# A change to a kernel

A Trainium2 kernel in raw Bass. Each change is traced through the code before it is run; then its result is given, and at the end why.

## The inputs

From the reference program:

~~~python
D_MODEL = 1024
BATCH = 1
SEQ = 256
DEPTH = 2
QBLK = 128
NORM_EPS = 1e-6
ROPE_BASE = 10000.0
MAX_POS_OFFSET = 4096
A_HEADS = 8
A_HEAD_DIM = 64
IDX_HEADS = 4
IDX_DIM = 64
DSA_TOPK = 256
A_WIDTH = A_HEADS * A_HEAD_DIM
B_HEADS = 4
B_QK_DIM = 64
B_V_DIM = 128
RET_CHUNK = 128
B_WIDTH = B_HEADS * B_V_DIM
C_HEADS = 4
C_QK_DIM = 64
C_V_DIM = 128
C_WIDTH = C_HEADS * C_V_DIM
D_HEADS = 8
D_NOPE_DIM = 64
D_ROPE_DIM = 32
D_V_DIM = 64
D_Q_LORA = 256
D_KV_LORA = 128
D_WIDTH = D_HEADS * D_V_DIM
EVEN_MIX_WIDTH = A_WIDTH + B_WIDTH
ODD_MIX_WIDTH = C_WIDTH + D_WIDTH
EVEN_WIDTHS = (A_WIDTH, A_WIDTH, A_WIDTH, A_WIDTH,
               IDX_HEADS * IDX_DIM, IDX_DIM, IDX_HEADS,
               B_HEADS * B_QK_DIM, B_HEADS * B_QK_DIM,
               B_WIDTH, B_WIDTH)
ODD_WIDTHS = (C_HEADS * 2 * C_QK_DIM, C_HEADS * 2 * C_QK_DIM,
              C_WIDTH, C_WIDTH,
              D_Q_LORA, D_KV_LORA, D_ROPE_DIM, D_WIDTH)
EVEN_IN = sum(EVEN_WIDTHS)
N_MEM = 256
def setup_inputs(seed=0):
    out = dict(first_inputs(seed))
    for name, value in second_inputs(seed + 1).items():
        if name != "x":
            out[name + "_2"] = value
    return out
def setup_inputs(seed=0):
    import zlib
    import numpy as np
    out = dict(_drawn_inputs(seed))
    spreads = {}
    factors = {'diff_subln': 4.51,
     'mla_q_norm': 8.0,
     'mla_kv_norm': 8.0,
     'a_cmp_pe_k_2': 8.0,
     'a_cmp_pe_v_2': 8.0,
     'b_w_mem_kv_2': 2.913,
     'ffn_conv_b_2': 8.0}
    for name, (base, spread) in spreads.items():
        noise = np.random.default_rng([zlib.crc32(name.encode()), seed]).standard_normal(out[name].shape)
        drawn = base * np.exp(spread * noise) if base else spread * noise
        out[name] = jnp.asarray(drawn.astype(out[name].dtype))
    for name, factor in factors.items():
        out[name] = (out[name] * factor).astype(out[name].dtype)
    return out
~~~

## The kernel

This version passes the check below. Parts that the changes do not touch are left out, as marked.

~~~python
import math
from contextlib import ExitStack
import numpy as np
import concourse.bass as bass
from concourse import mybir
F = mybir.dt.float32
R = mybir.dt.float32r
I32 = mybir.dt.int32
ALU = mybir.AluOpType
ACT = mybir.ActivationFunctionType
AX = mybir.AxisListType.X
P = 128
T = 256
# ... lines 14 to 27 left out
def stream_plan():
# ... lines 29 to 74 left out
    tiles("o_k", o, span(512, 512))
# ... lines 76 to 157 left out
class Tally:
# ... lines 159 to 162 left out
    def mark(self, topic, key, by):
        n = self.count.get(topic, 0) + by
# ... lines 165 to 173 left out
class Engine:
# ... lines 175 to 180 left out
    def wait_ge(self, topic, *key):
        t = self.tally
        if t.sems is None:
            return
        v = t.at[topic, key] if key else t.count.get(topic, 0)
        if v > self.seen.get(topic, 0):
            self.i.wait_ge(t.sems[topic], v)
            self.seen[topic] = v
    def sig(self, topic, *key, by=1):
        self.tally.mark(topic, key, by)
        return (self.tally.sems[topic] if self.tally.sems else None), by
    def fill(self, bank, *emptied_by):
        for step in self.emptied.get(bank, ()):
            self.wait_ge(*step)
        self.emptied[bank] = emptied_by
class Group:
    def __init__(self, g, kind, q, sides, W, h0, n, at, z=0):
        self.g, self.kind, self.q, self.sides, self.W, self.h0, self.n, self.at, self.z = g, kind, q, sides, W, h0, n, at, z
        self.nb = W // P
        self.turned = sides[0:1] if kind == "diff" else sides
        self.m = self.l = self.banks = self.slots = self.pts = self.out = None
        self.turn_banks = None
        self.slots_before = self.pts_before = None
    def column(self, side, c):
        if self.kind == "diff":
            return len(self.sides[0]) * side + c
        if self.kind == "nsa":
            h, z = self.sides[side][c]
            return 2 * (h - self.h0) + z
        return self.sides[side][c] - self.h0
def build(nc, inp, out_dram):
    with ExitStack() as ctx:
        _build(nc, ctx, inp, out_dram, stream_plan()[0])
def _build(nc, ctx, inp, out_dram, plan):
    def sb(name, shape, dt=F):
        return ctx.enter_context(nc.sbuf_tensor(name, shape, dt))
    raw = sb("raw", [P, NRAW, UNIT])
    whi = sb("whi", [P, NSPLIT, UNIT], R)
    wlo = sb("wlo", [P, NSPLIT, UNIT], R)
    x = sb("x", [P, 2, DM])
    rows = sb("rows", [P, 2, DM])
    thi = sb("thi", [P, 8, T], R)
    tlo = sb("tlo", [P, 8, T], R)
    r2 = sb("r2", [P, 2048], R)
    vecs = sb("vecs", [P, 2, DM])
    sm = sb("sm", [P, 6, 512])
    pt = sb("pt", [P, 4, 512])
    kmT = sb("kmT", [P, 2, 2, T])
    vm = sb("vm", [P, 2, 2, T])
    tb = sb("tb", [P, 12 * T])
    stat = sb("stat", [P, 1024])
    ident = sb("ident", [P, P])
    scaled = sb("scaled", [P, P])
    tri = sb("tri", [P, T])
    relb = sb("relb", [32, 12])
    cols = sb("cols", [P, 4])
    cmpmask = sb("cmpmask", [P, 2, 15])
    conv = sb("conv", [P, 2, 22, 4])
    w2 = sb("w2", [P, 2, 192])
    peT = sb("peT", [P, 2, 16])
    lamb = sb("lamb", [P, 256])
    small = sb("small", [P, 512])
    bc = sb("bc", [P, 512])
    nhalf = sb("nhalf", [P, 8])
# ... lines 245 to 251 stand in the diff
    hotrev = sm[0:32, 5, 0:384]
    ipos, fpos = small[:, 0:256].bitcast(I32), small[:, 256:512]
    csr = small[:, 0:256]
    subln, qkvn = bc[:, 0:128], bc[:, 128:512]
    bl = arena[0:12, AW - 384:AW]
    lamp = lamb[:, :].rearrange("p (a b n) -> p a b n", a=2, b=2)
    half = [slice(0, 512), slice(512, 1024)]
    ghi = r2[:, 0:1024].rearrange("p (s n) -> p s n", s=2)
    glo = r2[:, 1024:2048].rearrange("p (s n) -> p s n", s=2)
    l2hi = r2[:, 0:768].rearrange("p (k n) -> p k n", k=3)
    l2lo = r2[:, 768:1536].rearrange("p (k n) -> p k n", k=3)
    r2hi = r2[:, 0:1024].rearrange("p (k n) -> p k n", k=4)
    r2lo = r2[:, 1024:2048].rearrange("p (k n) -> p k n", k=4)
    class Area:
        def __init__(self):
            self.at = 0
        def get(self, *shape):
            n = int(np.prod(shape))
            v = arena[:, self.at:self.at + n]
            self.at += n
            assert self.at <= AW, self.at
            if len(shape) == 2:
                v = v.rearrange("p (a b) -> p a b", a=shape[0])
            if len(shape) == 3:
                v = v.rearrange("p (a b c) -> p a b c", a=shape[0], b=shape[1])
            return v
    stats = {}
    def st(key, n):
        if key not in stats:
            at = sum(m for _, m in stats.values())
            assert at + n <= 1024
            stats[key] = (at, n)
        at = stats[key][0]
        return stat[:, at:at + n]
    A = Area()
    E = dict(qT=A.get(4, T), kT=A.get(4, T), iqT=A.get(2, T), ikT=A.get(T), iw=A.get(2, 4), av=A.get(2, 512),
             bv=A.get(2, 512), ag=A.get(2, 512), pre=A.get(4, T), post=A.get(4, T), sc=A.get(384),
             dmask=A.get(384), rtmp=A.get(2, T), mx8=A.get(2, 8))
    E["bg"] = E["pre"].rearrange("p k n -> p (k n)").rearrange("p (q n) -> p q n", q=2)
    A = Area()
    O = dict(qT=A.get(4, T), kT=A.get(4, T), vv=A.get(2, 512), dg=A.get(2, 512), qf=A.get(8, T),
             kr=A.get(T), dv=A.get(2, 512), ltmp=A.get(T), kf=A.get(8, T))
    O["cg"] = O["qf"][:, 0:4, :].rearrange("p k n -> p (k n)").rearrange("p (q n) -> p q n", q=2)
    O["lrows"] = O["kf"][:, 0:3, :].rearrange("p a n -> p (a n)").rearrange("p (a n) -> p a n", a=2)
    A = Area()
    N = dict(qT=A.get(6, T), qmT=A.get(2, T), kc2=A.get(T), vc2=A.get(T), kk=A.get(2, T), vsw=A.get(2, 128),
             gte=A.get(2, 36), blk=A.get(2, 16, 15), hid=A.get(2, 16), hrep=A.get(2, 128),
             vbd=A.get(4, 64), kcmp=A.get(32), pc=A.get(2, 384), pcT=A.get(2, 384), more=A.get(6, 512))
    N["hrow"], N["otmp"] = N["pcT"].rearrange("p q n -> p (q n)")[:, 0:512], arena[:, 2048:2560]
    A = Area()
    M = dict(qT=A.get(6, T), kT=A.get(6, T), vv=A.get(2, 768), qmT=A.get(2, T), more=A.get(6, 512))
    A = Area()
    FFN = dict(apad=A.get(2, 2 * 258), cvt=A.get(2, 512), gf=A.get(2, 512), up0=A.get(2, 512))
    U, unit_name = {}, []
    for u, p in enumerate(plan):
        U.setdefault(p["name"], []).append(u)
        unit_name.append(p["name"])
# ... lines 309 to 320 left out
    TILED = ("mk0", "mk1", "e_idx", "e_rot", "e_q", "e_k", "o_q", "o_kr", "o_k", "a_c", "a_qm", "a_q", "b_qm", "b_k", "b_q")
# ... lines 322 to 354 left out
    in_turn(*both("o_lora"), *both("o_v"), *each("o_q"), *each("o_kr"), *[("o_uq", i) for i in range(4)],
            *[("o_ukv", i) for i in range(4)], *each("o_k"), *both("o_dg"), *both("o_cg"))
# ... lines 357 to 360 left out
    def group(kind, q, sides, h0, n, at, W=None, z=0):
# ... lines 362 to 414 left out
    EVEN += woven(slots, (0, [[("rt", 0, 1)], [("rt", 0, 2)], [("rt", 1, 0)], [("rt", 1, 1)], [("rt", 1, 2)], [("rt", 2, 0)], [], [], [("brow",)]]), (2, [[("iw",)], [("score", 0)], [("score", 1)]]), (5, [[("top", k)] for k in range(8)] + [[("top_mask",)]]),
# ... lines 416 to 437 left out
    slots += tile_steps("o_k") + chunk_steps("o_dg") + chunk_steps("o_cg")
# ... lines 439 to 474 left out
    after = {2: [("log", m0)], 3: [("log", m1)], 4: turn_of(m0), 5: turn_of(m1) + done(m0) + [("log", g2)], 6: done(m1), 7: [("mix", "b", 0)] + turn_of(g2),
             8: done(g2), 9: [("log", g3)], 10: [("log", g4)], 11: turn_of(g3), 12: turn_of(g4) + done(g3), 13: done(g4), 14: [("mix", "b", 1)],
             15: [("log", g5)]}
# ... lines 478 to 483 left out
    def sp_loads(s, units):
        for u in units:
# ... lines 486 to 493 left out
            s.i.dma_start(raw[:, u % NRAW, 0:n], src).then_inc(*s.sig(f"raw{u % NRAW}", u, by=16))
# ... lines 495 to 506 left out
    def dve_split(d, upto):
        for u in due(d, upto - 1):
            j, n = split_no[u] % NSPLIT, plan[u]["len"]
            d.wait_ge("hi", u)
            d.i.tensor_tensor(wlo[:, j, 0:n], raw[:, u % NRAW, 0:n], whi[:, j, 0:n].bitcast(F), ALU.subtract).then_inc(*d.sig("lo", u))
# ... lines 512 to 581 left out
    def dve_rows_t(d, k, q):
        for i in range(2):
            b, c = 2 * q + i, slice(q * P, q * P + P)
            d.wait_ge("thi", k, b)
            d.i.tensor_tensor(tlo[:, 4 * i:4 * i + 4, c], ps[:, 4 + b, :].rearrange("p (k n) -> p k n", k=4),
                              thi[:, 4 * i:4 * i + 4, c].bitcast(F), ALU.subtract).then_inc(*d.sig("tlo", k, b))
# ... lines 588 to 600 left out
    def dve_mix(d, s, i):
        hi, lo, n = mixed(2 * i)
        d.wait_ge("mix_hi", s, i)
        d.i.tensor_tensor(lo[:, n:n + 2, :], ps[:, 6, :].rearrange("p (k n) -> p k n", k=2), hi[:, n:n + 2, :].bitcast(F), ALU.subtract
# ... lines 605 to 640 left out
    def mask_of(g, side, c):
# ... lines 642 to 644 left out
        if g.kind in ("nsa", "moba"):
            h = cell[0] if g.kind == "nsa" else cell
            return TB[:, h, 128:256] if g.q == 0 else TB[:, h, :]
# ... lines 648 to 661 left out
    def pe_log(p, g):
# ... lines 663 to 665 left out
            p.wait_ge("ev", "e_k", h1 // 2)
        elif g.kind == "mla":
            p.wait_ge("evd", "o_uq", h1 // 2)
            p.wait_ge("ev", "o_ukv", 1)
            p.wait_ge("ev", "krep")
        elif g.kind == "diff":
            p.wait_ge("ev", "o_q", h1)
            p.wait_ge("ev", "o_k", h1)
        elif g.kind == "mem":
            p.wait_ge("ev", ("a_qm", "b_qm")[g.z], 1)
            p.wait_ge("ev", f"mk{g.z}", 1)
        elif g.kind == "nsa":
            p.wait_ge("ev", "a_q", h1 // 2)
            p.wait_ge("ev", "a_c", 1)
        else:
            p.wait_ge("ev", "b_q", h1 // 2)
            p.wait_ge("ev", "b_k", h1 // 2)
        for s in range(2):
            p.fill(g.banks[s], ("exp" if g.kind == "mem" else "mask", g.g))
        for c in range(len(g.sides[0])):
            for s in range(2):
                q_, k_ = scores(g, s, c)
                mm = p.i.matmul(ps[:, g.banks[s], c * g.W:c * g.W + g.W], q_, k_, start=True, stop=True)
        mm.then_inc(*p.sig("log", g.g))
    def pe_turn(p, g, side):
        p.wait_ge("mul" if g.kind == "diff" else "exp", g.g)
        bank = g.turn_banks[(g.g + side) % len(g.turn_banks)]
        p.fill(bank, ("pt_dve" if side else "pt_act", g.g))
        for k in range(len(g.turned[side]) * g.nb):
            mm = p.i.transpose(ps[:, bank, k * P:k * P + P], g.slots[side][:, k * P:k * P + P], ident[:, :])
        mm.then_inc(*p.sig("turn", g.g, side))
    def pe_val(p, g):
        for s in range(len(g.turned)):
            p.wait_ge("pt_dve" if s else "pt_act", g.g)
        if g.kind == "dsa":
            p.wait_ge("ev", "e_av", 1)
        elif g.kind == "mla":
            p.wait_ge("evd", "o_ukv", 3)
        elif g.kind == "diff":
            p.wait_ge("ev", "o_v", 1)
        elif g.kind == "mem":
            p.wait_ge("evd", f"mv{g.z}", 1)
        elif g.kind == "nsa":
            p.wait_ge("evd", "a_v", 1)
        else:
            p.wait_ge("ev", "b_v0" if g.h0 < 8 else "b_v1", 1)
        p.fill(g.out, ("fin", g.g))
        wide = P if g.kind == "diff" else 64
        for s, cells in enumerate(g.turned):
            for c in range(len(cells)):
                o = g.column(s, c) * wide
                for y in range(g.nb):
                    k = (c * g.nb + y) * P
                    mm = p.i.matmul(ps[:, g.out, o:o + wide], g.pts[s][:, k:k + P], value(g, s, c, y), start=y == 0, stop=y == g.nb - 1)
        mm.then_inc(*p.sig("val", g.g))
    def dve_mask(d, g):
        n, W = len(g.sides[0]), g.W
# ... lines 723 to 729 stand in the diff
            d.wait_ge("turn", g.slots_before.g, len(g.slots_before.turned) - 1)
        d.wait_ge("log", g.g)
        scale = 96.0 ** -0.5 if g.kind == "mla" else 1.0
        for s in range(2):
            if g.kind == "mem":
                mx = d.i.tensor_reduce(g.m[:, s * n:s * n + n], ps[:, g.banks[s], 0:n * W].rearrange("p (h w) -> p h w", h=n), AX,
                                       ALU.max, negate=True)
                continue
            for c in range(n):
                mx = d.i.tensor_tensor_reduce(g.slots[s][:, c * W:c * W + W], ps[:, g.banks[s], c * W:c * W + W], mask_of(g, s, c),
                                              -scale, 3e38, ALU.add, ALU.min, g.m[:, s * n + c:s * n + c + 1])
        mx.then_inc(*d.sig("mask", g.g))
    def act_exp(a, g):
        n, W = len(g.sides[0]), g.W
        a.wait_ge("mask", g.g)
        if g.kind == "mem" and g.slots_before is not None:
            a.wait_ge("turn", g.slots_before.g, 1)
        for s in range(2):
            for c in range(n):
                o, l = g.slots[s][:, c * W:c * W + W], g.column(s, c)
                i = ps[:, g.banks[s], c * W:c * W + W] if g.kind == "mem" else o
                ex = a.i.activation(o, i, ACT.Exp, bias=g.m[:, s * n + c:s * n + c + 1], scale=1.0 if g.kind == "mem" else -1.0,
                                    accum_out=g.l[:, l:l + 1])
        ex.then_inc(*a.sig("exp", g.g))
    def dve_mul(d, g):
        n, W = len(g.sides[0]), g.W
        d.wait_ge("exp", g.g)
        d.i.reciprocal(g.l, g.l).then_inc(*d.sig("dve"))
        d.wait_ge("lam", "d")
        d.wait_ge("dve")
        d.i.tensor_scalar(g.l[:, n:2 * n], g.l[:, n:2 * n], st("lam", 4)[:, 3:4], None, ALU.mult).then_inc(*d.sig("dve"))
        for c in range(n):
            p1 = g.slots[0][:, c * W:c * W + W]
            mu = d.i.tensor_scalar(p1, p1, g.l[:, c:c + 1], None, ALU.mult)
        mu.then_inc(*d.sig("dve"))
        d.wait_ge("dve")
        for c in range(n):
            p1, p2 = g.slots[0][:, c * W:c * W + W], g.slots[1][:, c * W:c * W + W]
            mu = d.i.scalar_tensor_tensor(p1, p2, g.l[:, n + c:n + c + 1], p1, ALU.mult, ALU.add)
        mu.then_inc(*d.sig("mul", g.g))
    def act_pt(a, g, side):
        if side == 0:
            n, bank = len(g.turned[0]) * g.W, g.turn_banks[g.g % len(g.turn_banks)]
            if g.pts_before is not None:
                a.wait_ge("val", g.pts_before.g)
            a.wait_ge("turn", g.g, 0)
            a.i.activation(g.pts[0][:, 0:n], ps[:, bank, 0:n], ACT.Copy).then_inc(*a.sig("pt_act", g.g))
    def dve_pt(d, g, side):
        if side == 1:
            n, bank = len(g.turned[1]) * g.W, g.turn_banks[(g.g + 1) % len(g.turn_banks)]
            if g.pts_before is not None:
                d.wait_ge("val", g.pts_before.g)
            d.wait_ge("turn", g.g, 1)
            d.i.tensor_copy(g.pts[1][:, 0:n], ps[:, bank, 0:n]).then_inc(*d.sig("pt_dve", g.g))
    def dve_fin(d, g):
        n = g.n
        out = rows[:, g.q, g.at:g.at + n * 64].rearrange("p (h d) -> p h d", h=n)
# ... lines 787 to 794 left out
        elif g.kind == "nsa":
# ... lines 796 to 804 left out
            d.i.tensor_tensor(both_.rearrange("p (c d) -> p c d", d=64), ps[:, g.out, 0:2 * n * 64].rearrange("p (c d) -> p c d", d=64),
                              l.unsqueeze(2).to_broadcast([P, 2 * n, 64]), ALU.mult).then_inc(*d.sig("dve"))
# ... lines 807 to 809 left out
        else:
            d.i.reciprocal(g.l[:, 0:n], g.l[:, 0:n]).then_inc(*d.sig("dve"))
            d.wait_ge("dve")
            f = d.i.tensor_tensor(out, ps[:, g.out, 0:n * 64].rearrange("p (h d) -> p h d", h=n),
                                  g.l[:, 0:n].unsqueeze(2).to_broadcast([P, n, 64]), ALU.mult)
# ... lines 815 to 826 left out
    def act_vec(a, i):
        a.i.dma_start(vecs[:, i % 2, :], inp["vecs"][i:i + 1, :].partition_broadcast(P).rearrange("p a n -> p (a n)")
                      ).then_inc(*a.sig(f"vec{i % 2}", i, by=16))
# ... lines 830 to 875 left out
        dve_vec(d, gname)
        d.wait_ge("var", s, q)
        for n in range(2):
            d.i.scalar_tensor_tensor(rows[:, q, half[n]], ps[:, 2 * q + n, :], ag[:, 0:1], vec(gname)[:, half[n]],
                                     ALU.subtract, ALU.mult).then_inc(*d.sig("normed", s, q, n))
        dve_vec(d, bname)
        d.wait_ge("root", s, q)
        for n in range(2):
            d.wait_ge("normed", s, q, n)
            d.i.scalar_tensor_tensor(x[:, q, half[n]], rows[:, q, half[n]], ag[:, 1:2], vec(bname)[:, half[n]],
                                     ALU.mult, ALU.add).then_inc(*d.sig("xw", s, q, n))
    def pool_layer_norm(g, s, q):
        pool_root(g, st(f"bag{s}{q}", 2)[:, 1:2], LN_EPS, (s, q), "var", s, q)
    START = [("tile", "mk0", 0), ("rms", 0), ("tile", "mk0", 1), ("tile", "mk1", 0), ("rms", 1), ("tile", "mk1", 1)]
    START += by_rows("mv0", 0) + by_rows("mv1", 0) + [("T", 1, 0)] + by_rows("mv0", 1) + [("rt", 0, 0)] + by_rows("mv1", 1)
    def sp_start(s):
        s.i.dma_start(ident[:, :], inp["ident"]).then_inc(*s.sig("c_ident", "all", by=16))
        for q in range(2):
            s.i.dma_start(rows[:, q, :], inp["mem"][q * P:q * P + P, :]).then_inc(*s.sig(f"c_mem{q}", "all", by=16))
        sp_loads(s, range(0, 2))
        s.i.dma_start(x[:, :, :], inp["x"].rearrange("(b p) d -> p b d", p=P)).then_inc(*s.sig("c_x", "all", by=16))
        sp_loads(s, range(2, 7))
        s.i.dma_start(ipos, broadcast("pos")).then_inc(*s.sig("c_even", "pos", by=16))
        s.i.dma_start(cols[:, :], inp["cols"]).then_inc(*s.sig("c_even", "cols", by=16))
        s.i.dma_start(tri[:, :], inp["tri"]).then_inc(*s.sig("c_even", "tri", by=16))
        s.i.dma_start(hotrev, inp["hotrev"]).then_inc(*s.sig("c_bias", "hotrev", by=16))
        s.i.dma_start(relb[:, :], inp["relb"]).then_inc(*s.sig("c_bias", "relb", by=16))
        sp_loads(s, range(7, 12))
        s.i.dma_start(tb[:, 0:1536], inp["decay"]).then_inc(*s.sig("c_decay", "all", by=16))
        s.i.dma_start(lamb[:, :], broadcast("lam")).then_inc(*s.sig("c_odd", "lam", by=16))
        s.i.dma_start(bc[:, :], broadcast("lnorm")).then_inc(*s.sig("c_odd", "all", by=16))
        s.i.dma_start(cmpmask[:, :, :].rearrange("p b n -> p (b n)"), inp["cmpmask"]).then_inc(*s.sig("c_nsa", "mask", by=16))
        s.i.dma_start(w2[:, :, :].rearrange("p a n -> p (a n)"), inp["w2"]).then_inc(*s.sig("c_nsa", "w2", by=16))
        s.i.dma_start(peT[:, :, :].rearrange("p a n -> p (a n)"), inp["pe"]).then_inc(*s.sig("c_nsa", "all", by=16))
        s.i.dma_start(conv[:, :, :, :].rearrange("p a b n -> p (a b n)"), inp["conv"]).then_inc(*s.sig("c_conv", "all", by=16))
    def pe_start(p):
        p.wait_ge("c_ident", "all")
        for q in range(2):
            if q == 0:
                pe_warm(p, 8, 7)
            p.wait_ge(f"c_mem{q}", "all")
            pe_rows_t(p, 0, q)
        pe_warm(p, 8, 3)
        p.wait_ge("tlo", 0, 3)
        for what, *a in START:
            if what == "tile":
                pe_tile(p, *a, ("ev", *a))
            elif what == "chunk":
                pe_chunk(p, *a, ("evd", a[0], a[2]))
            elif what == "T":
                pe_rows_t(p, *a)
    def act_rotation(a, z):
        ang, rr = E["post"][:, 0, :], E["post"][:, 2, :]
        a.wait_ge("turned_angle", z)
        a.i.activation(ang, rr, ACT.Abs).then_inc(*a.sig("abs", z))
        a.i.activation(rot[:, 2 * z + 1, :], rr, ACT.Sin).then_inc(*a.sig("sin", z))
        a.wait_ge("cos_angle", z)
        a.i.activation(rot[:, 2 * z, :], ang, ACT.Sin).then_inc(*a.sig("cos", z))
# ... lines 934 to 940 stand in the diff
        act_vec(a, 0)
        for q in range(2):
            act_rows_t(a, 0, q)
        act_split(a, AHEAD - 1)
        a.wait_ge("c_x", "all")
        a.wait_ge("tp", 0, 3)
        for q in range(2):
            act_squares(a, "pre0", q)
        for what, *k in START:
            if what in ("tile", "chunk"):
                u, q = unit_of(what, k)
                act_split(a, ahead(u, q))
            if what == "tile":
                a.wait_ge("lin", *k)
                a.i.activation(kmT[:, int(k[0][2]), k[1], :], ps[:, BANK[k[0], k[1]], 0:T], ACT.Copy).then_inc(*a.sig("ev", *k))
            elif what == "T":
                act_rows_t(a, *k)
            elif what == "rms" and k[0] == 1:
                a.wait_ge("hrow", "pre0", 1, 1)
                for i in range(1, 3):
                    act_vec(a, i)
    C1, C2 = 6.28125, 0.0019350051879882812
    C3 = 2 * math.pi - C1 - C2
    MAGIC = 12582912.0
    def dve_rotation(d, z, k):
        ang, kk, rr = (E["post"][:, n, :] for n in range(3))
        if z == 0 and k == 0:
            d.wait_ge("c_even", "tri")
            d.i.tensor_copy(fpos, ipos).then_inc(*d.sig("angle"))
        if k == 0 and z < 2:
            if z:
                d.wait_ge("cos", 0)
            d.wait_ge("angle")
            d.i.tensor_scalar(ang, fpos, cols[:, z:z + 1], None, ALU.mult).then_inc(*d.sig("angle"))
            d.wait_ge("angle")
            d.i.tensor_scalar(kk, ang, 1.0 / (2 * math.pi), MAGIC, ALU.mult, ALU.add).then_inc(*d.sig("angle"))
            d.wait_ge("angle")
            d.i.tensor_scalar(kk, kk, MAGIC, None, ALU.subtract).then_inc(*d.sig("angle"))
        elif k == 1:
            for n, c in enumerate((C1, C2, C3)):
                d.wait_ge("angle")
                d.i.scalar_tensor_tensor(rr, kk, -c, rr if n else ang, ALU.mult, ALU.add).then_inc(*d.sig("angle"))
            d.wait_ge("angle")
            d.i.tensor_scalar(rr, rr, 3.1415925, -3.1415925, ALU.min, ALU.max).then_inc(*d.sig("turned_angle", z))
        elif k == 2:
            d.wait_ge("abs", z)
            d.i.tensor_scalar(ang, ang, -1.0, math.pi / 2, ALU.mult, ALU.add).then_inc(*d.sig("cos_angle", z))
        else:
            d.wait_ge("cos", 1)
            d.i.tensor_scalar(rot[:, 3, :], rot[:, 3, :], cols[:, 2:3], None, ALU.mult).then_inc(*d.sig("rot", 0))
            d.wait_ge("rot", 0)
            for o, y in ((64, 2), (96, 3)):
                d.i.tensor_copy(csr[o:o + 32, :], rot[o:o + 32, y, :]).then_inc(*d.sig("rot", o))
    def dve_start(d):
        for q in range(2):
            dve_rows_t(d, 0, q)
        for what, *a in START:
            if what in ("tile", "chunk"):
# ... lines 999 to 1009 left out
    def pool_start(g):
        g.i.memset(nhalf[:, :], -0.5).then_inc(*g.sig("nhalf", 0))
        g.i.memset(bl[:, 256:384], NEG).then_inc(*g.sig("bl_neg", 0))
# ... lines 1013 to 1017 left out
    def pe_even(p):
        for what, *a in EVEN:
# ... lines 1020 to 1074 left out
            elif what == "brow":
                p.wait_ge("c_bias", "relb")
                p.fill(3, ("brow", 0))
                p.i.matmul(ps[0:12, 3, 0:384], relb[:, :], hotrev, start=True, stop=True).then_inc(*p.sig("brow_t", 0))
    def act_even(a):
        for what, *k in EVEN:
# ... lines 1081 to 1117 left out
            elif what == "brow":
# ... lines 1119 to 1123 left out
    def dve_even(d):
# ... lines 1125 to 1127 left out
        for what, *a in EVEN:
# ... lines 1129 to 1201 left out
            elif what == "brow":
                d.wait_ge("brow_t", 0)
                d.i.tensor_copy(bl[:, 0:256], ps[0:12, 3, 0:256]).then_inc(*d.sig("brow", 0))
# ... lines 1205 to 1207 left out
    def pool_even(g):
        for what, *a in EVEN:
# ... lines 1210 to 1215 left out
            elif what == "rope":
                z, y = a[0] // 2, a[0] % 2
                if a[0] == 0:
                    g.wait_ge("ev", "e_rot", 3)
                    g.wait_ge("iwT", 0)
                    g.wait_ge("rot", 0)
                x1, x2 = E["pre"][:, 2 * z, :], E["pre"][:, 2 * z + 1, :]
                c1, c2 = (rot[:, 0, :], rot[:, 1, :]) if y == 0 else (rot[:, 1, :], rot[:, 0, :])
# ... lines 1224 to 1230 left out
    def pe_odd(p):
        for what, *a in ODD:
            if what == "T":
                pe_rows_t(p, *a)
            elif what == "tile":
                pe_tile(p, *a, ("kr", 1) if a[0] == "o_kr" else ("ev", *a))
# ... lines 1237 to 1247 left out
                p.wait_ge("l2lo", 1)
                for t in range(4):
                    i, c = 2 * a[0] + t // 2, slice(t * P, t * P + P)
                    b = BANK["o_uq", i]
                    if t % 2 == 0:
                        p.fill(b, ("ev", "o_uq", i), ("evd", "o_uq", i))
                    o = ps[:, b, (t % 2) * T:(t % 2) * T + T]
                    for k in range(2):
                        p.i.matmul(o, wh[:, k, c], l2hi[:, k, :], start=k == 0, stop=False)
                        p.i.matmul(o, wh[:, k, c], l2lo[:, k, :], start=False, stop=False)
                        mm = p.i.matmul(o, wl[:, k, c], l2hi[:, k, :], start=False, stop=k == 1)
                    if t % 2:
                        mm.then_inc(*p.sig("lin", "o_uq", i))
            elif what == "ukv":
                wh, wl = pe_weights(p, U["o_ukv"][0])
                for t in range(4):
                    i, c = t // 2, slice(t * P, t * P + P)
                    b = BANK["o_ukv", i]
                    if t % 2 == 0:
                        p.fill(b, ("ev", "o_ukv", i))
                    o = ps[:, b, (t % 2) * T:(t % 2) * T + T]
                    p.i.matmul(o, wh[:, 0, c], l2hi[:, 2, :], start=True, stop=False)
                    p.i.matmul(o, wh[:, 0, c], l2lo[:, 2, :], start=False, stop=False)
                    mm = p.i.matmul(o, wl[:, 0, c], l2hi[:, 2, :], start=False, stop=True)
                    if t % 2:
                        mm.then_inc(*p.sig("lin", "o_ukv", i))
                for q in range(2):
                    b, c = BANK["o_ukv", 2 + q], slice(q * P, q * P + P)
                    p.fill(b, ("evd", "o_ukv", 2 + q))
                    p.i.matmul(ps[:, b, :], l2hi[:, 2, c], wh[:, 0, 512:1024], start=True, stop=False)
                    p.i.matmul(ps[:, b, :], l2hi[:, 2, c], wl[:, 0, 512:1024], start=False, stop=False)
                    p.i.matmul(ps[:, b, :], l2lo[:, 2, c], wh[:, 0, 512:1024], start=False, stop=True).then_inc(*p.sig("lin", "o_ukv", 2 + q))
            elif what == "log":
                pe_log(p, *a)
            elif what == "turn":
                pe_turn(p, *a)
            elif what == "val":
                pe_val(p, *a)
            elif what == "mix":
                for q in range(2):
                    p.wait_ge("gated", "d" if a[1] < 2 else "c", q)
                pe_mix(p, *a)
            elif what == "proj":
                pe_project(p, *a, False)
    def act_odd(a):
        for what, *k in ODD:
            w = unit_of(what, k)
            if w:
                act_split(a, ahead(*w))
            if what == "T":
                act_rows_t(a, *k)
                if k[1] == 1:
                    a.wait_ge("normed", "e", 1, 1)
                    act_vec(a, 3)
                    a.wait_ge("hrow", "pre1", 1, 1)
                    act_vec(a, 4)
            elif what == "tile" and k[0] != "o_kr":
                name, t = k
# ... lines 1306 to 1319 stand in the diff
                    for y in range(2 if q else 0):
                        a.wait_ge("lin", name, y)
                        for z, (c, n) in enumerate(((0, 256), (256, 128))):
                            sq = a.i.activation(O["lrows"][:, y, c:c + n], ps[:, BANK[name, y], c:c + n], ACT.Square, scale=n ** -0.5,
                                                accum_out=st(f"lora{y}", 2)[:, z:z + 1])
                        sq.then_inc(*a.sig("sq", "lora", y))
                else:
                    a.wait_ge("lin", name, q)
                    a.i.activation(O["vv" if name == "o_v" else name[2:]][:, q, :], ps[:, BANK[name, q], :],
                                   ACT.Copy if name == "o_v" else ACT.Silu).then_inc(*a.sig("ev", name, q))
            elif what == "lam":
                a.wait_ge("lam", "b")
                a.i.activation(st("lam", 4)[:, 0:2], st("lam", 4)[:, 0:2], ACT.Exp).then_inc(*a.sig("lam_exp", 0))
            elif what == "l2":
                for q in range(2):
                    a.wait_ge("l2t", q)
                    a.i.activation(l2hi[:, :, q * P:q * P + P], ps[:, 4 + q, 0:384].rearrange("p (k n) -> p k n", k=3), ACT.Copy
                                   ).then_inc(*a.sig("l2hi", q))
            elif what == "uq":
                for i in (2 * k[0], 2 * k[0] + 1):
                    a.wait_ge("lin", "o_uq", i)
                    a.i.activation(O["qf"][0:64, 2 * i:2 * i + 2, :], ps[0:64, BANK["o_uq", i], :].rearrange("p (t n) -> p t n", t=2), ACT.Copy
                                   ).then_inc(*a.sig("ev", "o_uq", i))
            elif what == "ukv":
                for i in range(2):
                    pv = ps[:, BANK["o_ukv", i], :].rearrange("p (t n) -> p t n", t=2)
                    a.wait_ge("lin", "o_ukv", i)
                    a.i.activation(O["kf"][0:64, 4 * i:4 * i + 4:2, :], pv[0:64, :, :], ACT.Copy).then_inc(*a.sig("ev", "o_ukv", "even", i))
                    a.i.activation(O["kf"][0:64, 4 * i + 1:4 * i + 4:2, :], pv[64:128, :, :], ACT.Copy).then_inc(*a.sig("ev", "o_ukv", i))
            elif what == "log":
                act_exp(a, *k)
            elif what == "turn":
                act_pt(a, *k)
            elif what == "fin":
                act_fin(a, *k)
            elif what == "mix":
                act_mix(a, *k)
            elif what == "norm":
                act_post_norm(a, "o", "post1", k[1])
    def dve_odd(d):
        lam = st("lam", 4)
        for what, *k in ODD:
            w = unit_of(what, k)
            if w:
                dve_split(d, ahead(*w))
            if what == "T":
                dve_rows_t(d, *k)
            elif what == "chunk" and k[0] == "o_lora" and k[1] == len(U["o_lora"]) - 1 and k[2] == 1:
                for q in range(2):
                    ss = st(f"lora{q}", 2)
                    d.wait_ge("c_odd", "all")
                    d.wait_ge("root", "lora", q)
                    for z, (c, n) in enumerate(((0, 256), (256, 128))):
                        y = d.i.scalar_tensor_tensor(O["lrows"][:, q, c:c + n], ps[:, BANK["o_lora", q], c:c + n], ss[:, z:z + 1],
                                                     qkvn[:, c:c + n], ALU.mult, ALU.mult)
                    y.then_inc(*d.sig("lora", q))
            elif what == "tile" and k[0] == "o_kr":
                b = BANK["o_kr", 0]
                d.wait_ge("lin", "o_kr", 0)
                d.i.tensor_tensor(O["kr"][0:64, :], ps[0:64, b, 0:T], rot[0:64, 2, :], ALU.mult).then_inc(*d.sig("kr", 0))
                d.i.tensor_tensor(O["ltmp"][0:64, :], ps[64:128, b, 0:T], rot[64:128, 3, :], ALU.mult).then_inc(*d.sig("kr", 1))
                d.wait_ge("kr", 1)
                d.i.tensor_tensor(O["kr"][64:128, :], O["kr"][0:64, :], O["ltmp"][0:64, :], ALU.add).then_inc(*d.sig("kr", 2))
            elif what == "uq":
                for i in (2 * k[0], 2 * k[0] + 1):
                    d.wait_ge("lin", "o_uq", i)
                    d.i.tensor_tensor(O["qf"][64:128, 2 * i:2 * i + 2, :], ps[64:128, BANK["o_uq", i], :].rearrange("p (t n) -> p t n", t=2),
                                      csr[64:128, :].unsqueeze(1).to_broadcast([64, 2, T]), ALU.mult).then_inc(*d.sig("evd", "o_uq", i))
# ... lines 1388 to 1404 left out
            elif what == "l2":
                for q in range(2):
                    d.wait_ge("l2hi", q)
                    c = slice(q * P, q * P + P)
                    d.i.tensor_tensor(l2lo[:, :, c], ps[:, 4 + q, 0:384].rearrange("p (k n) -> p k n", k=3), l2hi[:, :, c].bitcast(F),
# ... lines 1410 to 1551 left out
                a.i.activation(N["hrow"][0:15, :], ps[0:15, 2, :], ACT.Gelu_apprx_tanh).then_inc(*a.sig("hidr", 0))
            elif what == "cmp":
                lg = N["pc"].rearrange("p q (h n) -> p (q h) n", h=12)[:, :, 0:15]
                a.wait_ge("cmp_less", 0)
                a.i.activation(lg, lg, ACT.Exp).then_inc(*a.sig("cmp_exp", 0))
            elif what == "cmpt":
                q = k[0]
                a.wait_ge("pcTt", q)
                a.i.activation(N["pcT"][:, q, :], ps[:, 5, 0:384], ACT.Copy).then_inc(*a.sig("pcT", q))
            elif what == "log":
                act_exp(a, *k)
            elif what == "turn":
                act_pt(a, *k)
            elif what == "mix":
                act_mix(a, *k)
    def dve_nsa(d):
        for what, *k in NSA:
            w = unit_of(what, k)
            if w:
                dve_split(d, ahead(*w))
            if what == "T":
                dve_rows_t(d, *k)
            elif what == "chunk" and k[1] == len(U["a_v"]) - 1 and k[2] == 1:
                for q in range(2):
                    d.wait_ge("lin", "a_v", q)
                    d.i.tensor_copy(N["vsw"][:, q, :], ps[:, BANK["a_v", q], 0:128]).then_inc(*d.sig("evd", "a_v", q))
                for q in range(2):
                    d.wait_ge("ev", "a_v", q)
                    d.i.tensor_scalar(N["gte"][:, q, :], N["gte"][:, q, :], 1.0, None, ALU.add).then_inc(*d.sig("dve"))
                    d.wait_ge("dve")
                    d.i.reciprocal(N["gte"][:, q, :], N["gte"][:, q, :]).then_inc(*d.sig("gate", q))
            elif what == "blocks":
                d.wait_ge("c_nsa", "all")
                d.wait_ge("ev", "a_c", 0)
                for z in range(2):
                    for j in range(2):
                        win = N[("kc2", "vc2")[z]][:, 16 * j:16 * j + 240].rearrange("p (n j two) -> p j n two", two=2, j=8)[:, :, :, 0]
                        d.i.tensor_tensor(N["blk"][:, z, 8 * j:8 * j + 8, :], win,
                                          peT[:, z, 8 * j:8 * j + 8].unsqueeze(2).to_broadcast([P, 8, 15]), ALU.add
                                          ).then_inc(*d.sig("blk", z, j))
            elif what == "comp" and k[0] == 2:
                d.wait_ge("hidt", 0)
                d.i.tensor_copy(N["hid"][:, :, 0:15], ps[:, 2, 0:32].rearrange("p (c n) -> p c n", c=2)[:, :, 0:15]).then_inc(*d.sig("hid", 0))
                d.wait_ge("zero", 1)
                for c in range(2):
                    d.i.tensor_copy(N["hrep"][:, c, :].rearrange("p (r n) -> p r n", r=4)[:, :, 0:15],
                                    ps[:, 2, 32 + 16 * c:47 + 16 * c].unsqueeze(1).to_broadcast([P, 4, 15])).then_inc(*d.sig("hrep", c))
            elif what == "comp" and k[0] == 3:
                d.wait_ge("kc", 0)
                d.wait_ge("zero", 3)
                for o in range(2):
                    d.i.tensor_copy(N["kcmp"][64 * o:64 * o + 64, 16 * o:16 * o + 15], ps[64 * o:64 * o + 64, 2, 0:15]
                                    ).then_inc(*d.sig("kcmp", o))
                for o in range(4):
                    d.i.tensor_copy(N["vbd"][32 * o:32 * o + 32, o, :], ps[32 * o:32 * o + 32, 2, 64:128]).then_inc(*d.sig("kcmp", 2 + o))
            elif what == "cmp":
                lg4 = N["pc"].rearrange("p q (h n) -> p q h n", h=12)[:, :, :, 0:15]
                lg = N["pc"].rearrange("p q (h n) -> p (q h) n", h=12)[:, :, 0:15]
# ... lines 1610 to 1616 stand in the diff
                d.i.tensor_tensor(lg4[:, 1], sc[:, 1, :, 0:15], TB[:, :, 31:256:16], ALU.add).then_inc(*d.sig("cmp_in", 0))
                d.wait_ge("cmp_in", 0)
                d.i.tensor_reduce(m, lg, AX, ALU.max).then_inc(*d.sig("dve"))
                d.wait_ge("dve")
                d.i.tensor_tensor(lg, lg, m.unsqueeze(2).to_broadcast([P, 24, 15]), ALU.subtract).then_inc(*d.sig("cmp_less", 0))
                d.wait_ge("cmp_exp", 0)
                for q in range(2):
                    mu = d.i.tensor_tensor(lg4[:, q], lg4[:, q], cmpmask[:, q, :].unsqueeze(1).to_broadcast([P, 12, 15]), ALU.mult)
                mu.then_inc(*d.sig("dve"))
                d.wait_ge("dve")
                d.i.tensor_reduce(l, lg, AX, ALU.add).then_inc(*d.sig("dve"))
                d.wait_ge("dve")
                d.i.tensor_scalar(l, l, 1e-30, None, ALU.max).then_inc(*d.sig("dve"))
                d.wait_ge("dve")
                d.i.reciprocal(l, l).then_inc(*d.sig("dve"))
                d.wait_ge("dve")
                d.wait_ge("gate", 1)
                l3 = l.rearrange("p (q h) -> p q h", q=2)
                d.i.tensor_tensor(l3, l3, N["gte"][:, :, 0:36:3], ALU.mult).then_inc(*d.sig("dve"))
                d.wait_ge("dve")
                d.i.tensor_tensor(lg, lg, l.unsqueeze(2).to_broadcast([P, 24, 15]), ALU.mult).then_inc(*d.sig("pc", 0))
            elif what == "cmpo":
                y = k[0]
                d.wait_ge("cmpv", y)
                d.wait_ge("fin", nsa[3 * y + 2].g)
                v = rows[:, :, T * y:T * y + T]
                d.i.tensor_tensor(v, v, ps[:, 5, :].rearrange("p (q n) -> p q n", q=2), ALU.add).then_inc(*d.sig("cmpo", y))
            elif what == "log":
                dve_mask(d, *k)
            elif what == "turn":
                dve_pt(d, *k)
            elif what == "fin":
                dve_fin(d, *k)
            elif what == "mix":
                dve_mix(d, *k)
            elif what == "norm":
                dve_layer_norm(d, "a", "g10", "b10", k[1], "proj", "a", k[1])
    def pool_nsa(g):
        g.wait_ge("xw", "o", 1, 1)
        for k, v in enumerate((N["pc"], N["hrep"], N["vbd"], N["kcmp"])):
            g.i.memset(v, 0.0).then_inc(*g.sig("zero", k))
        g.wait_ge("zero", 0)
        g.i.memset(N["pc"][:, 0, :].rearrange("p (h n) -> p h n", h=12)[:, :, 7:15], NEG).then_inc(*g.sig("zero", 4))
        for what, *k in NSA:
            if what == "norm":
                pool_layer_norm(g, "a", k[1])
    def feed(l):
        n, k = f"f_in{l}_0", (7, 10)[l]
        out = [("add_x", 0)] + by_rows(n, 0) + [("T", k, 1), ("add_x", 1)] + by_rows(n, 1)
        for j in range(1, 11):
            first = j == 1
            out += [("up", j, 0)] + [("jt",)] * first + [("up", j, 1)] + [("conv", 0)] * first + [("up", j, 2)] + [("acts", 0)] * first
            out += [("conv", j), ("up", j, 3)] + [("halves", 0)] * first
            if j > 1:
                out += [("down", j - 2, 0, 0), ("acts", j), ("down", j - 2, 0, 1), ("down", j - 2, 1, 0), ("down", j - 2, 1, 1)]
            else:
                out.append(("acts", j))
            out.append(("halves", j))
# ... lines 1675 to 1795 left out
    def dve_halves(d, l, j):
        s = j % 2
        d.wait_ge("ghi", l, j)
        d.i.tensor_tensor(glo[:, s, :], FFN["gf"][:, s, :], ghi[:, s, :].bitcast(F), ALU.subtract).then_inc(*d.sig("glo", l, j))
# ... lines 1800 to 1923 left out
    def sp_program(s):
        sp_start(s)
        sp_loads(s, range(12, len(plan)))
        for q in range(2):
            for n in range(2):
                s.wait_ge("xw", "f1", q, n)
                s.i.dma_start(out_dram[q * P:q * P + P, half[n]], x[:, q, half[n]]).then_inc(*s.sig("stored", q, n, by=16))
# ... lines 1931 to 1977 left out
def kernel(**inputs):
# ... lines 1979 to 1982 left out
    aps = {k[3:]: nc.dram_tensor(k, v.shape, mybir.dt.from_np(v.dtype), kind="ExternalInput").ap()
           for k, v in arrays.items()}
    out = nc.dram_tensor("out_0", (T, DM), F, kind="ExternalOutput").ap()
# ... lines 1986 to 1988 left out
~~~

## The check

Each version is built for the chip and then run in the instruction-level simulator with its race detector on. The run must end, and the outputs must be finite and agree with the reference within bounds. A version can fail by a data race, a semaphore race, a deadlock, NaN or inf, wrong values, a read of memory that it has not written, or a refusal by the build. The simulator fills memory that was never written with NaN and refuses most reads of bytes that still belong to an earlier tile. The race detector takes semaphore waits and drains, with what follows from them, as order. Queue order serves between TensorE's matmuls and transposes, except in the row-tile case below; on another engine it does not order a compute instruction's write after an earlier compute instruction's read, whatever the distance. It also counts as data races, when nothing orders them, two engines on one PSUM bank and 32-partition quadrant, reads included; two matmuls from different row tiles of one tiling mode into one bank and quadrant; and two Pool instructions in which different Q7 cores both read or both write the same 16 partitions, the cores being counted from each operand's start partition. A wait on an engine's compute instruction covers its earlier compute instructions. Most reads of SBUF or PSUM bytes last written under another tensor's name are refused, padding included.

## Change 1, to the kernel above

~~~diff
--- before.py
+++ after.py
@@ -245,7 +245,7 @@
     AW = 9728
     arena = sb("arena", [P, AW])
     ps = ctx.enter_context(nc.psum_tensor("ps", [P, 8, 512], F))
-    brow = nc.dram_tensor("brow", [12, P * 385], F, kind="Internal").ap()
+    brow = nc.dram_tensor("brow", [12, 16 * 392], F, kind="Internal").ap()
     decay = tb[:, 0:1536].rearrange("p (h n) -> p h n", h=4)
     rot = tb[:, 1536:2560].rearrange("p (k n) -> p k n", k=4)
     TB = tb[:, :].rearrange("p (h n) -> p h n", h=12)
@@ -723,7 +723,7 @@
         if g.kind == "dsa":
             d.wait_ge("dmask", 1)
         elif g.kind in ("nsa", "moba"):
-            d.wait_ge("tbl", 0)
+            d.wait_ge("tbl", 7)
         elif g.kind != "mem":
             d.wait_ge("c_even", "tri")
         if g.kind != "mem" and g.slots_before is not None:
@@ -934,7 +934,7 @@
     def act_brow(a):
         a.wait_ge("brow", 0)
         a.wait_ge("bl_neg", 0)
-        a.i.dma_start(bass.AP(brow.tensor, 0, [[P * 385, 12], [385, P], [1, 384]]), bl.unsqueeze(1).to_broadcast([12, P, 384])
+        a.i.dma_start(bass.AP(brow.tensor, 0, [[16 * 392, 12], [392, 16], [1, 384]]), bl.unsqueeze(1).to_broadcast([12, 16, 384])
                       ).then_inc(*a.sig("brow_w", 0, by=16))
     def act_start(a):
         a.wait_ge("c_mem1", "all")
@@ -1306,14 +1306,17 @@
                 a.wait_ge("lin", name, t)
                 a.i.activation(O[name[2] + "T"][:, t, :], ps[:, BANK[name, t], 0:T], ACT.Copy, scale=0.125 if name == "o_q" else 1.0
                                ).then_inc(*a.sig("ev", name, t))
+                for j in (2 * t, 2 * t + 1) if name == "o_k" else ():
+                    a.wait_ge("rot", 96)
+                    a.wait_ge("kr", 2)
+                    a.i.dma_start(TB[j:P:8, :, :], bass.AP(brow.tensor, 127 - j, [[384, 16], [16 * 392, 12], [1, T]])
+                                  ).then_inc(*a.sig("tbl", j, by=16))
             elif what == "tile":
                 a.wait_ge("l2t", 1)
                 a.wait_ge("brow_w", 0)
                 a.wait_ge("kr", 2)
                 a.i.activation(O["kf"][64:128, :, :], O["kr"][64:128, :].unsqueeze(1).to_broadcast([64, 8, T]), ACT.Copy
                                ).then_inc(*a.sig("ev", "krep"))
-                a.wait_ge("rot", 96)
-                a.i.dma_start(TB, bass.AP(brow.tensor, 127, [[384, P], [P * 385, 12], [1, T]])).then_inc(*a.sig("tbl", 0, by=16))
             elif what == "chunk" and k[1] == len(U[k[0]]) - 1:
                 name, _, q = k
                 if name == "o_lora":
@@ -1610,7 +1613,7 @@
                 m, l = st("cm", 24), st("cl", 24)
                 d.wait_ge("zero", 0)
                 d.wait_ge("zero", 4)
-                d.wait_ge("tbl", 0)
+                d.wait_ge("tbl", 7)
                 d.wait_ge("cmp", 0)
                 sc = ps[:, 2, 0:384].rearrange("p (q h n) -> p q h n", q=2, h=12)
                 d.i.tensor_tensor(lg4[:, 0, :, 0:7], sc[:, 0, :, 0:7], TB[:, :, 159:256:16], ALU.add)
~~~

### Trace

1. Hunks in order.
 - `brow`, a DRAM scratch, shrinks from `[12, P * 385]` to `[12, 16 * 392]`.
 - `dve_mask` waits on `"tbl", 7` instead of `"tbl", 0` for nsa and moba groups.
 - `act_brow` writes 16 copies of each `bl` row at pitch 392 instead of 128 copies at pitch 385.
 - `act_odd`, `o_k` tiles: two new ACT DMAs per tile into `TB[j:P:8, :, :]`, each adding 16 to `tbl`, after waits on `rot` 96 and `kr` 2. The single `TB` load and its `rot` 96 wait leave the `o_kr` branch.
 - `dve_nsa`, `cmp`: the wait becomes `"tbl", 7`.

2. Old mapping. The write put `bl[h, c]` at `h*49280 + r*385 + c`. The read took `127 + 384*p + h*49280 + t`, which is `385*p + (127 - p + t)`. So `TB[p, h, t] = bl[h, 127 - p + t]`.

3. New mapping. The write is `[[16 * 392, 12], [392, 16], [1, 384]]`, placing `bl[h, c]` at `h*6272 + 392*r + c`. The read is offset `127 - j` with `[[384, 16], [16 * 392, 12], [1, T]]`.
 - Destination index i of `TB[j:P:8]` is partition p = j + 8i.
 - Source is `127 - j + 384*i + 6272*h + t` = `392*i + (127 - j - 8*i + t)` + 6272h = `392*i + (127 - p + t)` + 6272h. The same column comes from copy i.
 - j=0, i=0: columns 127..382 of copy 0.
 - j=3, i=7, p=59: start 124 + 2688 = 2812 = 392*7 + 68, and 127 - 59 = 68.
 - j=7, i=15, p=127: start 120 + 5760 = 5880 = 392*15 + 0, columns 0..255.
 The values match the old ones everywhere.

4. Could a read meet DRAM that was never written? Each copy has columns 0..383 written and 384..391 as a gap. The reads span 0 at lowest (p=127) to 382 at highest (p=0, t=255). The last element, at p=120, is 5887 + 255 + 11*6272 = 75134, below 12*6272 = 75264. No gap byte is touched and nothing leaves the tensor.

5. Shapes. `bl.unsqueeze(1).to_broadcast([12, 16, 384])` has the same counts as the destination. `j:P:8` for j = 0..7 gives 16 partitions, so the destination is [16, 12, 256] and the source [16, 12, 256]. Both have a contiguous last dimension of 1024 bytes. Each load has 192 runs, far below 65,535 descriptors per engine.

6. Is a partition step of 8 legal? The one-row step in the Trainium skill's SBUF page is stated for compute engines. For DMA, the DMA page says the partition is taken from dim 0 and warns about later dims stepping partitions. Here the stride of 8 rows is in dim 0; dim 1 steps 256 elements within a row. The warning is not met. The skill does not state outright that a DMA dim 0 may step several rows, so a small doubt about the builder remains.

7. Do all eight loads get issued? `tiles("o_k", o, span(512, 512))` covers 512 columns, four tiles of 128, matching `O["kT"]` with four slots. The branch runs t=0 with j 0,1; t=1 with 2,3; t=2 with 4,5; t=3 with 6,7. With `name == "o_q"` the conditional yields `()` and issues none. The generator parses as `((2*t, 2*t+1) if name == "o_k" else ())`, as needed.

8. Semaphore values. `sig("tbl", j, by=16)` records 16, 32, ..., 128 if tiles come in order. `wait_ge("tbl", 7)` is then 128, the total of all eight. Loads in flight together can fill each other's counts at intermediate values, which would spoil a wait on 16 or 112. Only 128 is waited for in the printed lines, and reaching it needs every increment. Both printed waits on `tbl` were moved; a wait in an omitted line cannot be judged.

9. Is `brow` complete before the new reads? The new block has no `brow_w` wait of its own. ACT executes `a.wait_ge("brow_w", 0)` in the `o_kr` tile branch. The printed `in_turn` lists `each("o_kr")` ahead of `each("o_k")`, with `o_uq` and `o_ukv` between, and `slots += tile_steps("o_k")` comes in a late slot block. ACT follows `ODD` in sequence, so the DMA trigger for j=0 issues after that wait passed. The single increment of 16 is complete there, so the write has landed.

10. Who still uses the bytes being overwritten? `tb` holds `decay` in 0:1536 and `rot` in 1536:2560.
 - The DVE reads of `rot[0:64, 2]` and `rot[64:128, 3]` carry `kr` 0 and 1; ACT waits for `kr` 2, a later DVE instruction.
 - The `csr` copies carry `rot` 64 and 96; ACT waits for 96.
 - The Pool rope reads and retention's `decay` reads belong to the even layer, and the old load faced them under these same waits at an earlier point. The issue point only moved later along the same ACT sequence, so every order that ACT had acquired still stands.
 - Later odd work uses `csr` in `small` and `tri`, both outside `tb`.

11. Do the eight loads collide with one another? Their partitions are j modulo 8, disjoint for different j. No element is written twice. A detector that bounded partitions by range rather than by element would object, but nothing printed says it does.

12. Did deleting the `rot` wait after `krep` free anything? The `krep` activation precedes it and reads only `O["kr"]`. The following ACT work, `uq` and `ukv`, reads PSUM and writes `qf` and `kf`. `rot` 96 is signalled by DVE during the rotation work, well before `kr` 2. No later ACT access of `rot` is printed.

13. `bl` occupies the arena's last 384 columns, under `kf`. ACT still waits for `brow_w` before `krep` writes `kf`, so the source of the smaller write is read out before reuse.

14. Readers. In `dve_mask`, nsa and moba pass 128 before `mask_of` touches `TB`. In `cmp`, the reads `TB[:, :, 159:256:16]` and `TB[:, :, 31:256:16]` follow the new wait. Diff and mla groups use `tri`, so odd-layer logs need no `tbl`. Deadlock would need an `o_k` evacuation to depend on `TB`; it depends on `lin`, `rot` and `kr`, all produced earlier.

15. Weighing. The address algebra, coverage, final count and overwrite order all hold. The riskiest new access is the stride-8 `TB` load reading `brow`; its order is closed by `a.wait_ge("brow_w", 0)` in the `o_kr` step together with `a.wait_ge("kr", 2)`, and its readers by `d.wait_ge("tbl", 7)`. Residual risks are the builder's view of the stepped partition slice and unseen `tbl` waits. The forecast is a pass.

Verdict before the run: it passes the check (chance of passing: 86 in 100).

### Result

The version passed the check. It also gave the right result on a Trainium2 chip.

## Why change 1 passed

A near version failed with a data race:

~~~text
RaceCondition: Single-core race (core 0)
WRITE(arena) without proper synchronization with prior op READ(arena) that updates s_brow_w to 16, but this WRITE only waited on s_brow_w >= 0. The prior op is SDMA packets on HWDGE queue of Activation (qActDynamicHW) engines 0,1,2,3,4,5,6,7,8,9,10,11 (#3 on engine 0).
Prior Instruction I-6857 : ACT DMACopy wait:S[s_bl_neg]>=1 out=[dt.float32@brow_set:[[392, 192], [1, 1], [1, 384]]] in=[dt.float32@arena_set+9344:[[9728, 12], [0, 16], [1, 384]]] queue=qActDynamicHW mode=Copy oob_is_err=True cce_op=AluOpType.bypass single_packet=False ant_dge_precooked=False  update:S[s_brow_w]+=16
[cut]
~~~

From that version to this one:

~~~diff
--- before.py
+++ after.py
@@ -1308,5 +1308,4 @@
                                ).then_inc(*a.sig("ev", name, t))
                 for j in (2 * t, 2 * t + 1) if name == "o_k" else ():
-                    a.wait_ge("brow_w", 0)
                     a.wait_ge("rot", 96)
                     a.wait_ge("kr", 2)
@@ -1315,4 +1314,5 @@
             elif what == "tile":
                 a.wait_ge("l2t", 1)
+                a.wait_ge("brow_w", 0)
                 a.wait_ge("kr", 2)
                 a.i.activation(O["kf"][64:128, :, :], O["kr"][64:128, :].unsqueeze(1).to_broadcast([64, 8, T]), ACT.Copy
~~~

The change could most easily have broken the hand-over of `bl`. The DMA in `act_brow` reads `arena[0:12, AW - 384:AW]`, columns 9344 to 9727. The `O` areas put `kf` at 7680 to 9727, so `bl` lies under half of slot 6 and all of slot 7, on partitions 0 to 11.

The `krep` activation writes `O["kf"][64:128, :, :]` and misses those partitions. The "ukv" activations with i=1 write `O["kf"][0:64, ...]` in slots 4 and 6, then 5 and 7, and hit them. ACT issued the DMA itself, but issue is not completion: as the skill's DMA page states, only the full count of 16 shows that it has finished.

The kept `a.wait_ge("brow_w", 0)` in the `o_kr` branch precedes "ukv" on ACT and gives that order. It also orders the `brow` write before the eight `TB` loads.

The near version had the wait only in the `o_k` loop, which follows "ukv". Its message names the DMA's read at `arena_set+9344` and a write that "only waited on s_brow_w >= 0". The cut message does not name the writer; likely it is a "ukv" activation with i=1.

The address map, the total of 128 on `tbl` and the unchanged waits before `TB` is overwritten also hold.

The trace in hindsight. The forecast was right. Steps 9 and 13 decided it: `brow_w` guards both the reads of `brow` and the source bytes under `kf`. Step 13 stops short, though: "before `krep` writes `kf`" concerns partitions 64 to 127, while `bl` is on 0 to 11; the endangering write is "ukv", which the same wait covers. Step 15 ranked the `TB` load as riskiest, whereas the near run failed on the `bl` read.

The numbers recount: 75134 below 75264, 2812, 5880, 192 runs, 128. Step 10 on the even layer's readers and step 8 on unseen `tbl` waits rested on left-out lines. The build and simulator accept the stride of 8 rows in dim 0 (step 6) and the interleaved loads (step 11); the chip run gave the right result.

To carry over. When a change moves a wait on a DMA that reads SBUF, list every later write to the source's exact columns and partitions, and check that the wait on the full count still precedes the first of them, even on the engine that issued the DMA.
